# A change to a kernel

A Trainium2 kernel in Tile. Each change is traced through the code before it is run; then its result is given, and at the end why.

## The inputs

From the reference program:

~~~python
D_MODEL = 1024
BATCH = 1
SEQ = 256
DEPTH = 1
HEAD_DIM = 64
N_HEADS_FOX = 8
N_HEADS_MOBA = 8
FOX_WIDTH = N_HEADS_FOX * HEAD_DIM
MOBA_WIDTH = N_HEADS_MOBA * HEAD_DIM
MIX_WIDTH = FOX_WIDTH + MOBA_WIDTH
IN_WIDTH = 3 * FOX_WIDTH + 3 * MOBA_WIDTH + N_HEADS_FOX
Q_BLOCK = 128
MOBA_BLOCK = 256
MOBA_TOPK = 3
MOBA_Q_CHUNK = 64
NUM_BUCKETS = 32
MAX_DISTANCE = 128
N_EXPERTS = 32
TOP_K = 4
D_EXPERT = D_MODEL
SWIGLU_LIMIT = 7.0
SWIGLU_ALPHA = 1.702
EXPERT_ROW_BLOCK = 128
RMS_EPS = 1e-6
D_FF = 2816
F_GROUPS = 4
F_GROUP_CH = 128
F_WIDTH = F_GROUPS * F_GROUP_CH
DA_HEADS = 4
DA_HEAD_DIM = 64
DA_V_DIM = 2 * DA_HEAD_DIM
QK_WIDTH = DA_HEADS * 2 * DA_HEAD_DIM
V_WIDTH = DA_HEADS * DA_V_DIM
GATE_WIDTH = 2 * D_MODEL
IN_WIDTH_2 = F_WIDTH + 2 * QK_WIDTH + V_WIDTH + GATE_WIDTH
REL_BUCKETS = 32
REL_MAX_DIST = 128
NORM_EPS = 1e-6
SUBLN_EPS = 1e-5
_drawn_inputs = setup_inputs
def setup_inputs(seed=0):
    out = dict(first_inputs(seed))
    for name, value in second_inputs(seed + 1).items():
        if name != "x":
            out[name + "_2"] = value
    return out
def setup_inputs(seed=0):
    import zlib
    import numpy as np
    out = dict(_drawn_inputs(seed))
    spreads = {}
    factors = {'g_post_ffn': 3.39,
     'b_router': 2.841,
     'b_gate_up': 8.0,
     'b_down': 8.0,
     'ffn1_norm_2': 6.884,
     'mix_norm_2': 4.402,
     'lambda_q2_2': 37.52,
     'lambda_k2_2': 200.0,
     'subln_g_2': 179.325,
     'ffn2_norm_2': 29.562,
     'final_norm_2': 22.516,
     'rel_bias_2': 7.101,
     'lambda_k1_2': 4.118}
    for name, (base, spread) in spreads.items():
        noise = np.random.default_rng([zlib.crc32(name.encode()), seed]).standard_normal(out[name].shape)
        drawn = base * np.exp(spread * noise) if base else spread * noise
        out[name] = jnp.asarray(drawn.astype(out[name].dtype))
    for name, factor in factors.items():
        out[name] = (out[name] * factor).astype(out[name].dtype)
    return out
~~~

## The kernel

This version passes the check below. Parts that the changes do not touch are left out, as marked.

~~~python
import numpy as np
from contextlib import ExitStack
import concourse.bass as bass
import concourse.tile as tile
from concourse import mybir
import concourse._compat as _compat
def _quiet(msg, *args, **kwargs):
    pass
_compat.warn_once_per_call_stack = _quiet
_compat.log.warn_once_per_call_stack = _quiet
try:
    bass.log.warn_once_per_call_stack = _quiet
# ... lines 13 to 16 left out
BF = mybir.dt.bfloat16
# ... lines 18 to 22 left out
PSUM = bass.MemoryType.PSUM
AX = mybir.AxisListType
T, D, KD = 256, 1024, 8
NE, SL = 32, 64
# ... lines 27 to 39 left out
def _consts():
    p = np.arange(128)
    ident = np.eye(128)
# ... lines 43 to 50 left out
    c1 = np.concatenate([ident, ones, iota, sel3, sel4], axis=1).astype(np.float32)
# ... lines 52 to 78 left out
def build(tc, A, out, dbg=None):
# ... lines 80 to 83 left out
    keep = ctx.enter_context(tc.tile_pool(name="keep", bufs=1))
# ... lines 85 to 101 left out
    ident, ones, iota, sel3 = c1[:, 0:128], c1[:, 128:256], c1[:, 256:384], c1[:, 384:416]
    sel4 = c1[:, 416:424]
    def V(name, j=None):
        a, b = _V[name]
        return vecs[:, a:b] if j is None else vecs[:, a + j:a + j + 1]
# ... lines 107 to 109 left out
    for n, js in (("ada", (0,)), ("win", (0,)), ("ada", (1,)), ("win", (1,)), ("ada", (2, 3)), ("small", ()),
                  ("win", (2, 5)), ("bexp", ()), ("ada", (4,)), ("win", (3,)), ("ada", (5, 6)), ("win", (4,)),
                  ("ada", (7,)), ("wout", (0,)), ("ada", (8, 9)), ("wout", (1,)), ("ada", (10, 11))):
        for j in js:
# ... lines 114 to 118 left out
    for e in range(NE):
        for j in range(4):
            add(("gu", e, j), A["w_gate_up"][e, 256 * j:256 * j + 256, :].rearrange("(k p) f -> p k f", p=128))
        for j in range(2):
            add(("dn", e, j), A["w_down"][e, 512 * j:512 * j + 512, :].rearrange("(k p) f -> p k f", p=128))
    def plan_ffn(n):
        for c in range(11):
            add((n, "gu", c), A[n + "_gu"][c])
            if c % 2 == 0:
                k0 = 2 * c
                nk = min(4, NFF - k0)
                add((n, "dn", c // 2), A[n + "_wd"][128 * k0:128 * (k0 + nk), :].rearrange("(k p) f -> p k f", p=128),
# ... lines 131 to 142 left out
    tiles = {}
    state = {"issued": 0, "done": {}}
    first2 = index["ffn1", "gu", 0]
    last_e = index["gu", NE - 1, 0]
    second_e = index["dn", 1, 0]
    def fill():
        while state["issued"] < len(plan):
            i = state["issued"]
            key, src, cols, parts = plan[i]
            if src is None:
# ... lines 153 to 155 left out
            free = [(state["done"].get(c, 0) if c is not None else -1, r, n)
                    for r, rg in enumerate(rings[:1 if i >= first2 else 2 if i >= last_e else 4 if i >= second_e else 5])
                    for n, c in enumerate(rg["slots"]) if c is None or c in state["done"]]
            if not free:
                return
            _, r, n = min(free)
# ... lines 162 to 176 left out
    def chunk(key):
        return tiles[index[key]]
    def release(key):
        i = index[key]
        tiles.pop(i)
        state["done"][i] = len(state["done"])
        fill()
    def split(pool, src, shape, tag, bufs, pattern=None):
        hi = pool.tile(shape, F32R, name=tag + "h", bufs=bufs)
        lo = pool.tile(shape, F32R, name=tag + "l", bufs=bufs)
        nc.scalar.activation(hi, src, AF.Copy)
        nc.vector.tensor_tensor(lo, src, hi.bitcast(F32), op=OP.subtract)
        return hi, lo
    class Stream:
# ... lines 191 to 193 left out
        def _make(self, n, eng=None):
            while self.made < min(n, len(self.pieces)):
# ... lines 196 to 198 left out
                src = view(chunk(key) if key else None)
# ... lines 200 to 206 left out
                nc.scalar.activation(dh, src, AF.Copy)
                (eng or nc.vector).tensor_tensor(dl, src, dh.bitcast(F32), op=OP.subtract)
                if last:
                    release(key)
                self.t[self.made] = (hi, lo)
                self.made += 1
        def get(self):
            self._make(self.used + 1)
            self.used += 1
            return self.t.pop(self.used - 1)
        def ahead(self, n=None, eng=None):
            self._make(self.used + (self.bufs - 1 if n is None else n), eng)
# ... lines 219 to 247 left out
    pa = fa.enter_context(tc.tile_pool(name="pa", bufs=1, side="right"))
    fs = ExitStack()
    ps = fs.enter_context(tc.tile_pool(name="psa", bufs=2, space=PSUM))
# ... lines 251 to 277 left out
    for q in range(4):
        for key, cuts in ((("ada", q), (0, 2048, 3072, 4096)), (("win", 0), (1024 * q, 1024 * q + 1024)),
                          (("win", 1), (1024 * q, 1024 * q + 1024))):
            for a, b in zip(cuts, cuts[1:]):
                nc.sync.dma_start(chunk(key)[:, a:b], A[key[0]][key[1]][:, a:b])
# ... lines 283 to 292 left out
    def csb_half(c):
        p = ps.tile([128, 512], F32, name="mm")
        for i in range(4):
            nc.tensor.matmul(p[:, 128 * i:128 * i + 128], lhsT=sg[:, 4 * c + i:4 * c + i + 1].to_broadcast([128, 128]),
                             rhs=ident, start=True, stop=True, skip_group_check=True)
# ... lines 298 to 301 left out
    def ada_cols(j, i, col):
        w = chunk(("ada", j))[:, 2048 + 1024 * i:3072 + 1024 * i]
        nc.vector.tensor_tensor_reduce(out=w, in0=w, in1=csb, scale=1.0, scalar=0.0, op0=OP.mult, op1=OP.add,
                                       accum_out=mod[:, col:col + 1])
        if i == 1:
            release(("ada", j))
    ada_row = {}
    def ada_rows(j, r, tag="sc"):
        w = chunk(("ada", j))
# ... lines 311 to 316 left out
        if r == 0:
            ada_row[0] = pa.tile([128, 256], F32, name="row", bufs=1)
            nc.scalar.activation(ada_row[0], p, AF.Copy)
        else:
            nc.vector.tensor_add(ada_row[0], ada_row[0], p)
    def ada_sum(n, dst, b, row=None, tag="sc", bufs=2):
        row = ada_row.pop(0) if row is None else row
# ... lines 324 to 339 left out
    rs = rstd_of(pa, pss, D, 1e-6, newton)
# ... lines 341 to 350 left out
    first = [ps.tile([128, 2, T], F32, name="vv", bufs=2) for _ in range(2)]
    first += [ps.tile([128, 2, T], F32, name="mm") for _ in range(2)]
    def first_products(n, k):
        wh, wl = ws.get()
# ... lines 355 to 371 left out
    def high(k):
        ht[k] = pa.tile([128, T], F32, name="sq", bufs=3)
        nc.scalar.activation(ht[k], xr[:, k], AF.Identity, bias=mod[:, k:k + 1], scale=gm[:, k:k + 1])
        nc.scalar.activation(hh[:, k], ht[k], AF.Copy)
    def low(k):
        (nc.gpsimd if k else nc.vector).tensor_tensor(hl[:, k], ht.pop(k), hh[:, k].bitcast(F32), op=OP.subtract)
    def ahead(n):
        ws.ahead(min(n, 16 - ws.used))
    P = first_products
    seq = [(normed, k) for k in range(4)] + [(scale, 0), (shift, 0), (high, 0), (low, 0), (ahead, 1), (scale, 1),
                                             (high, 1), (low, 1), (ahead, 2)]
    seq += [(normed, k) for k in range(4, 8)] + [(ahead, 4), (P, 0, 0)]
    for q in range(4):
# ... lines 385 to 391 left out
        seq += [(P, 0, k + 1), (P, 1, k), (P, 1, k + 1), (ahead, 4)]
# ... lines 393 to 399 left out
    def moba_table():
# ... lines 401 to 407 left out
        nc.sync.dma_start(tbd[:, :, :].rearrange("p h c -> h p c"), tb[:, None, :].to_broadcast([8, 16, 384]))
# ... lines 409 to 413 left out
    def moba_mask(i):
        b = biasM[:, 2 * i:2 * i + 2]
        nc.gpsimd.tensor_tensor(b, b, mask[:, None, :].to_broadcast([128, 2, T]), op=OP.add)
# ... lines 417 to 422 left out
    def proj_tile(st, p, bh, bl, kk=KD, ahead=True):
        for h in range(kk // 4):
            wh, wl = st.get()
# ... lines 426 to 429 left out
            if ahead:
                st.ahead()
    def proj_tok(st, p, bh, bl, between=None):
        for k in range(KD):
            if between:
                between(k)
            wh, wl = st.get()
# ... lines 437 to 439 left out
            st.ahead()
        return p
    bg = keep.tile([128, 3072], BF, name="bg")
    def expert_bias(i):
        b = chunk(("bexp",)) if i < 8 else None
        s, r = zip(*((slice(384 * j, 384 * j + 384), rest[:, 384 * (j % 4):384 * (j % 4) + 384])
                     for j in (i, i - 1, i - 3)))
        if i < 8:
            nc.scalar.activation(bg[0:96, s[0]], b[0:96, s[0]], AF.Copy)
            nc.gpsimd.tensor_tensor(r[0][0:64], b[0:64, s[0]], bg[0:64, s[0]], op=OP.subtract)
        if 1 <= i < 9:
            nc.scalar.activation(bg[0:64, s[1]], r[1][0:64], AF.Copy)
            nc.gpsimd.tensor_tensor(r[1][0:32], r[1][0:32], bg[0:32, s[1]], op=OP.subtract)
        if i >= 3:
            nc.vector.tensor_copy(bg[0:32, s[2]], r[2][0:32])
        if i == 7:
            release(("bexp",))
    def q_tile(n, j):
        p = ps.tile([128, T], F32, name="mm")
        proj_tile(ws, p, hh, hl)
        nc.scalar.activation(qT[n][:, j], p, AF.Copy, scale=0.125)
# ... lines 461 to 465 left out
    for j in range(2):
        nc.vector.tensor_copy(kT["a"][:, 2 * j:2 * j + 2], first[2 + j])
        nc.scalar.activation(qT["a"][:, 2 * j:2 * j + 2], first[j], AF.Copy, scale=0.125)
    for j in range(4):
        nc.gpsimd.tensor_copy(wf[:, :, 8 * j:8 * j + 8], wf8)
    ws.ahead()
# ... lines 472 to 474 left out
    az = pa.tile([32, T], F32, name="sq", bufs=3)
# ... lines 476 to 479 left out
    nc.vector.scalar_tensor_tensor(az, z, -1.0, z, op0=OP.mult, op1=OP.max)
    nc.scalar.activation(az, az, AF.Exp, scale=-1.0)
    nc.vector.tensor_scalar(az, az, 1.0, None, op0=OP.add)
    nc.scalar.activation(az, az, AF.Ln)
    nc.vector.scalar_tensor_tensor(z, z, 0.0, az, op0=OP.min, op1=OP.subtract)
    def cum_of(hd):
        cum[hd] = pf8.tile([32, T], F32R, name="cumS", bufs=2)
        nc.scalar.activation(cum[hd], cum["A"], AF.Copy, scale=sel32[0:32, hd:hd + 1])
    def forget_a():
        p = ps.tile([128, 2, 32], F32, name="sc", bufs=2)
        for tt in range(2):
            nc.tensor.transpose(p[:, tt], z[:, 128 * tt:128 * tt + 128], ident[0:32, 0:32])
        nc.vector.tensor_copy(lfT, p)
    def forget_b():
# ... lines 494 to 500 left out
        nc.scalar.activation(hi, pc, AF.Copy)
# ... lines 502 to 507 left out
    def between(k):
        if k == 3:
            forget_a()
        if k == 5:
            forget_b()
        if k:
            expert_bias(k - 1)
    for tt, p in enumerate(proj_tok(ws, [ps.tile([128, 512], F32, name="mm") for _ in range(2)], hh, hl, between)):
        nc.vector.tensor_copy(vt["a"][:, tt], p)
    PT = {}
# ... lines 518 to 551 left out
    def trans(h):
        s, _ = PT[h]
        pt = ps.tile([128, 384], F32, name="pt", bufs=1)
        for i in range(3):
            nc.tensor.transpose(pt[:, 128 * i:128 * i + 128], s[:, 128 * i:128 * i + 128], ident)
        st_[h] = pa.tile([128, 384], F32, name="st", bufs=2)
        if h % 2 or h > 7:
            nc.scalar.activation(st_[h], pt, AF.Copy)
        else:
            nc.vector.tensor_copy(st_[h], pt)
    def pv(h):
        n, hd = head(h)
        _, sm = PT.pop(h)
# ... lines 565 to 578 left out
    def mixT(j, tag="sc", bufs=2):
        _, mx = pmix.pop(j)
        pt = ps.tile([128, T], F32, name=tag, bufs=bufs)
        for i in range(2):
            nc.tensor.transpose(pt[:, 128 * i:128 * i + 128], mx[:, i], ident)
        nc.scalar.activation(mh[:, j], pt, AF.Copy)
        nc.vector.tensor_tensor(ml[:, j], pt, mh[:, j].bitcast(F32), op=OP.subtract)
    proj_out("b")
    for h in range(8):
# ... lines 588 to 598 left out
        j = {1: 4, 3: 5, 4: 6, 6: 7}.get(h)
# ... lines 600 to 602 left out
        if h == 0:
            pvb = [ps.tile([128, 512], F32, name="vv", bufs=2) for _ in range(2)]
        if h < 2:
            for k in range(4 * h, 4 * h + 4):
                if k == 4 * h + 2:
                    soft(h)
                wh, wl = ws.get()
# ... lines 610 to 612 left out
                ws.ahead()
# ... lines 614 to 637 left out
    def out_products(n):
        for _ in range(n):
            k, c, tt = units.pop(0)
            if tt == 0:
                piece[c] = ws.get()
# ... lines 643 to 645 left out
            if tt == 1:
                ws.ahead()
# ... lines 648 to 660 left out
    def along(dst, col, tag="sc", bufs=2, cs=(0, 1)):
        for c in cs:
            p = ps.tile([128, 512], F32, name=tag, bufs=bufs)
            for i in range(4):
                nc.tensor.matmul(p[:, 128 * i:128 * i + 128], lhsT=col[:, 4 * c + i:4 * c + i + 1].to_broadcast(
                    [128, 128]), rhs=ident, start=True, stop=True, skip_group_check=True)
            if dst[0] is None or c and dst[1] is None:
                dst[c] = p
            elif len(dst) == 2:
                nc.scalar.activation(dst[c], p, AF.Copy)
            else:
                for i in range(2):
                    nc.scalar.activation(dst[2 * c + i], p[:, 256 * i:256 * i + 256], AF.Copy)
# ... lines 674 to 683 left out
    for h in range(8, 17):
# ... lines 685 to 694 left out
        out_products({8: 2, 9: 2, 11: 2, 13: 2, 16: 2}.get(h, 4))
        j = {9: 3, 11: 4, 13: 5, 15: 6}.get(h)
# ... lines 697 to 707 left out
        if h == 13:
            gtmb = pa.tile([128, D], F32, name="csb")
        if h in (13, 14):
            along([gtmb[:, 0:512], gtmb[:, 512:1024]], gtm, cs=(h - 13,))
        if h == 14:
            lgc = pa.tile([128, NE], F32, name="lgc")
            p = ps.tile([128, NE], F32, name="sc", bufs=2)
            for k in range(KD):
                nc.tensor.matmul(p, lhsT=mod[:, 24 + k:25 + k].to_broadcast([128, 128]), rhs=wr[:, k], start=(k == 0),
                                 stop=(k == KD - 1))
            nc.vector.tensor_add(lgc, p, V("b_router"))
        if h == 15:
            xt = pa.tile([128, 2, D], F32, name="qkb")
# ... lines 721 to 741 left out
    def ada_last(r, i):
        w = chunk(("ada", 10 + r))
# ... lines 744 to 747 left out
        if i:
            release(("ada", 10 + r))
# ... lines 750 to 765 left out
    h2t = keep.tile([128, 2, D], F32, name="bias8")
# ... lines 767 to 773 left out
    def turned(tt, src):
        for c in range(2):
            p = flip[tt, c] = ps.tile([128, 4, 128], F32, name=("mm", "vv")[tt], bufs=2)
            for i in range(4):
                k = 4 * c + i
                nc.tensor.transpose(p[:, i], src[:, tt, 128 * k:128 * k + 128], ident)
    def taken(tt, eng):
        for c in range(2):
            d, p = xT[:, 4 * c:4 * c + 4, 128 * tt:128 * tt + 128], flip.pop((tt, c))
            if eng[c] == "a":
                nc.scalar.activation(d, p, AF.Copy)
# ... lines 785 to 794 left out
    gfb = [pa.tile([128, 256], F32, name="mix", bufs=4) for _ in range(4)]
# ... lines 796 to 849 left out
    rows = [pa.tile([128, 256], F32, name="sq", bufs=3) for _ in range(2)]
    for i in range(2):
        nc.scalar.activation(rows[i], pa_[:, 256 * i:256 * i + 256], AF.Copy)
# ... lines 853 to 876 left out
    for tt in range(2):
        nc.vector.tensor_scalar(S0[:, tt], iota[:, 0:SL], posm[:, tt, 0:1], None, op0=OP.is_equal)
# ... lines 879 to 901 left out
    xe = pe.tile([128, 4, 128], F32, name="xe", bufs=2)
    nc.scalar.activation(xe, p, AF.Copy)
    fs.close()
    ps = fm.enter_context(tc.tile_pool(name="pse", bufs=1, space=PSUM, reuse_waits="tile"))
    big = ExitStack()
    pacc = big.enter_context(tc.tile_pool(name="pacc", bufs=1, space=PSUM, side="right", reuse_waits="tile"))
    acc2 = [pacc.tile([128, 2, T], F32, name=f"acc{i}") for i in range(4)]
    acc = [acc2[k // 2][:, k % 2] for k in range(KD)]
    sel = pe.tile([128, NE], BF, name="sel")
    nc.vector.tensor_copy(sel, sel3)
    def slots(e, r, pair=None, S=None):
        z, nb = ("z", 1) if r else ("", 2)
        po = posm[:, :, e]
        if r:
            po = pe.tile([128, 2], F32, name="poz")
            nc.vector.tensor_scalar(po, posm[:, :, e], float(-(32 + SL * r)), None, op0=OP.add)
        made, S = S, pe.tile([128, 2, SL], F32, name="S" + z, bufs=nb) if S is None else S
        if r or e % 2 == 0:
            pair = pe.tile([128, 2, 128], F32, name="Sg" + z, bufs=nb)
        c = slice(0, 128) if r else slice(SL * (e % 2), SL * (e % 2) + SL)
        for tt in range(2):
            if made is None:
                nc.vector.tensor_scalar(S[:, tt], iota[:, 0:SL], po[:, tt:tt + 1], None, op0=OP.is_equal)
# ... lines 925 to 941 stand in the diff
            nc.tensor.transpose(p[:, 128 * tt:128 * tt + 128], Sg[:, tt], ident)
        s = (pool or pe).tile([128, T], F32, name="SgT" + ("z" if r else ""), bufs=1)
        nc.scalar.activation(s, p, AF.Copy)
        return s
    def again(src):
# ... lines 947 to 957 stand in the diff
                    for hf in range(2):
                        c = 1024 * i + 512 * hf
                        nc.tensor.matmul(p[64 * hf:64 * hf + 64], lhsT=lse, rhs=bg[0:96, c:c + 512], start=True,
                                         stop=False, skip_group_check=True)
                for kk in range(2):
                    k = 2 * j + kk
                    if r:
                        wk = again(A["w_gate_up"][e, 128 * k:128 * k + 128, 1024 * i:1024 * i + 1024])
                    else:
                        wk = w[:, kk, 1024 * i:1024 * i + 1024]
                    x = xe[:, k % 4, 64 * (k // 4):64 * (k // 4) + 64]
# ... lines 969 to 976 stand in the diff
        nc.scalar.activation(s, g, AF.Sigmoid, scale=1.702)
        nc.vector.tensor_mul(s, g, s)
        l = pe.tile([128, 512], F32, name="yz" if r else "lin", bufs=1)
        for c in (slice(0, 256), slice(256, 512)):
# ... lines 981 to 997 stand in the diff
            nc.tensor.matmul(py[64 * oh_:64 * oh_ + 64], lhsT=lse, rhs=bg[0:96, c:c + 512], start=True, stop=False,
                             skip_group_check=True)
        return py
    def down(e, py, at, r=0):
        for c in range(2):
            w = None if r else chunk(("dn", e, c)).rearrange("p (k f) -> p k f", k=4)
            for j in range(4):
                if r:
                    wk = again(A["w_down"][e, 512 * c + 128 * j:512 * c + 128 * j + 128, :])
                else:
                    wk = w[:, j]
                for oh_ in range(2):
                    nc.tensor.matmul(py[64 * oh_:64 * oh_ + 64], lhsT=at[:, j, 64 * c:64 * c + 64],
                                     rhs=wk[:, 512 * oh_:512 * oh_ + 512], start=False, stop=(c == 1 and j == 3),
                                     skip_group_check=True)
        if r:
# ... lines 1014 to 1021 stand in the diff
                nc.vector.tensor_copy(pair["y"][o:o + 64, c], py[0:64, c])
        else:
            nc.scalar.activation(pair["y"][o:o + 64, 0:512], py[0:64], AF.Copy)
        nc.vector.tensor_copy(pair["y"][o:o + 64, 512:1024], py[64:128])
    pair = {}
    def combine2(y, s, ks):
        for k in ks:
            nc.tensor.matmul(acc[k], lhsT=y[:, 128 * k:128 * k + 128], rhs=s, start=False, stop=False,
                             skip_group_check=True)
    def combine(y, s):
        for dd in range(4):
            for oh_ in range(2):
                nc.tensor.matmul(acc[4 * oh_ + dd], lhsT=y[64 * oh_:64 * oh_ + 64, 128 * dd:128 * dd + 128],
                                 rhs=s[64 * oh_:64 * oh_ + 64, :], start=False, stop=False, skip_group_check=True)
    def slots_q(e, n, shape, tag, g=None):
        po = pe.tile([128, 2], F32, name="poz", bufs=1)
        nc.vector.tensor_scalar(po, posm[:, :, e], -64.0, None, op0=OP.add)
        S = pe.tile(shape, F32, name=tag, bufs=1)
        for tt in range(2):
            nc.vector.tensor_scalar(S[:, tt, 0:32 * n].rearrange("p (g s) -> p g s", g=n),
                                    iota[:, None, 0:32].to_broadcast([128, n, 32]), po[:, tt:tt + 1],
                                    None if g is None else gate[:, tt, e:e + 1], op0=OP.is_equal,
                                    **({} if g is None else {"op1": OP.mult}))
        return S
    def gather_q(e, xe, p):
        S = slots_q(e, 1, [128, 2, SL], "Sz")
        for tt in range(2):
            for g in range(4):
                nc.tensor.matmul(p[32 * g:32 * g + 32, 0], lhsT=S[:, tt, 0:32], rhs=h2t[:, tt, T * g:T * g + T],
                                 start=(tt == 0), stop=(tt == 1), skip_group_check=True)
        x = pe.tile([128, T], F32, name="SgTz", bufs=1)
        nc.scalar.activation(x, p[:, 0], AF.Copy)
# ... lines 1054 to 1060 stand in the diff
            for g in range(4):
                c = slice(512 * g, 512 * g + 512)
                if k < 0:
# ... lines 1064 to 1071 stand in the diff
        nc.vector.tensor_scalar(g, p[0:64], 7.0, None, op0=OP.min)
        s = pe.tile([128, 512], F32, name="sig", bufs=1)[0:64]
        nc.scalar.activation(s, g, AF.Sigmoid, scale=1.702)
# ... lines 1075 to 1080 stand in the diff
            nc.tensor.transpose(p[:, j], l[:, 128 * j:128 * j + 128], ident[0:64, 0:64])
        at = pe.tile([128, 4, 64], F32, name="aTq")
        nc.scalar.activation(at, p, AF.Copy)
        st = sgT(slots_q(e, 4, [128, 2, 128], "Sgz", 1), 1)
        p = ps.tile([128, 512], F32, name="rot", bufs=1)
        lse = sel[0:96, e:e + 1].to_broadcast([96, 32])
        for o in range(2):
            nc.tensor.matmul(p[64 * o:64 * o + 32], lhsT=lse, rhs=bg[0:96, 2048 + 512 * o:2560 + 512 * o], start=True,
                             stop=False, skip_group_check=True)
        for j in range(4):
            for o in range(2):
                for c in range(2):
                    w = chunk(("dn", e, c)).rearrange("p (k f) -> p k f", k=4)
                    g = 64 * o + 32 * c
                    nc.tensor.matmul(p[g:g + 32], lhsT=at[:, j, 32 * c:32 * c + 32],
                                     rhs=w[:, j, 512 * o:512 * o + 512], start=(c == 1 and j == 0), stop=(j == 3),
                                     skip_group_check=True)
        y = pe.tile([128, 512], F32, name="yz", bufs=1)
        nc.scalar.activation(y, p, AF.Copy)
        return y, st
    bias2 = keep2.tile([128, 4, 2, T], F32, name="bias2")
    bscr = {}
    def buckets():
        pk = pl8.tile([128, T], I32, name="pk")
        pq = pl8.tile([128, 2], I32, name="pq")
        nc.gpsimd.dma_start(pk, bass.AP(tensor=A["pos"].tensor, offset=A["pos"].offset, ap=[[0, 128], [1, T]]))
        nc.gpsimd.dma_start(pq, A["pos"].rearrange("(a p) -> p a", p=128))
        bscr["b"] = bucket = pl8.tile([128, 2, T], BF, name="bucket")
        def hl(t, shape, nm):
            parts = []
            for i, (op, by) in enumerate(((OP.arith_shift_right, 12), (OP.bitwise_and, 4095))):
                ti = pl8.tile([128, 512], I32, name="aTz")[:, 0:shape[1]]
                nc.vector.tensor_scalar(ti, t, by, None, op0=op)
                if nm == "pk":
                    tf = pe.tile([128, 512], F32, name=("sig", "lin")[i], bufs=1)[:, 0:T]
                else:
                    tf = pl8.tile(shape, F32, name=nm + str(i))
# ... lines 1118 to 1122 left out
        qh, ql = hl(pq, [128, 2], "pq")
        rel = pe.tile([128, 2, T], F32, name="glu", bufs=1)
        for a in range(2):
            r1 = pl8.tile([128, 512], F32, name="aTz")[:, 0:T]
# ... lines 1127 to 1129 left out
        n = pl8.tile([128, 2, T], F32, name="nrel")
# ... lines 1131 to 1136 left out
    def bias_step(b):
        m = pl8.tile([128, 2, T], U8, name="bm", bufs=1)
        nc.vector.tensor_scalar(m, bscr["b"], float(b), None, op0=OP.is_equal)
        for h in range(4):
            t0 = _V["rel_bias_2"][0] + 4 * b + h
            val = vecs[:, t0:t0 + 1]
            if b == 0:
                nc.vector.tensor_copy(bias2[:, h], val[:, :, None].to_broadcast([128, 2, T]))
            else:
                nc.vector.copy_predicated(bias2[:, h], m, val[:, :, None].to_broadcast([128, 2, T]))
# ... lines 1147 to 1149 left out
    def ffn_pieces(n):
        gu_, dn_ = [], []
        for t in range(NFF):
            gu_.append([((n, "gu", t // 2), lambda c, t=t, i=i, h=h: c.rearrange("p (k n) -> p k n", k=KD)[
                :, 4 * h:4 * h + 4, 256 * i + 128 * (t % 2):256 * i + 128 * (t % 2) + 128],
                t % 2 == 1 and i == 1 and h == 1) for i in range(2) for h in range(2)])
            dn_.append([((n, "dn", t // 4), lambda c, t=t, h=h: c[:, 1024 * (t % 4) + 512 * h:
# ... lines 1157 to 1172 left out
            nc.scalar.activation(gate[:, tt], lg[:, tt], AF.Exp, bias=nm2[:, tt:tt + 1])
            nc.vector.scalar_tensor_tensor(gate[:, tt], gate[:, tt], 1.0, mk[:, tt], op0=OP.mult, op1=OP.mult,
                                           accum_out=gs[:, tt:tt + 1])
        nc.vector.reciprocal(gs, gs)
        for tt in range(2):
            nc.vector.tensor_scalar(gate[:, tt], gate[:, tt], gs[:, tt:tt + 1], None, op0=OP.mult)
        dump("gate", gate)
    gates()
    S, Sg = slots(0, 0, None, S0)
    for i in range(4):
        nc.vector.memset(acc2[i], 0.0)
    def rounds():
        full = [ET.PE, ET.Activation, ET.DVE, ET.Pool]
        why = "a count of at most 256 tokens"
        v = nc.values_load(cnt[0:1, NE:NE + 1], engines=full, min_val=0, max_val=T,
                           skip_runtime_bounds_check_because=why)
        with tc.If(v > 32 + SL):
            for e in range(NE):
                v = nc.values_load(cnt[0:1, e:e + 1], engines=full, min_val=0, max_val=T,
                                   skip_runtime_bounds_check_because=why)
                with ExitStack() as st:
# ... lines 1194 to 1202 stand in the diff
        if e == 2:
            close_ring()
            pl8 = fm.enter_context(tc.tile_pool(name="pl8", bufs=1, side="right", reuse_waits="tile"))
            buckets()
        if e == NE - 1:
            close_ring()
            close_ring()
            pws = fw.enter_context(tc.tile_pool(name="pws", bufs=1, reuse_waits="tile"))
            ws = Stream(pws, pieces, 8)
        nxt = slots(e + 1, 0, Sg) if e + 1 < NE else None
        v = nc.values_load(cnt[0:1, e:e + 1], engines=[ET.PE, ET.Activation, ET.DVE], min_val=0, max_val=T,
# ... lines 1214 to 1259 stand in the diff
        if nxt:
            Sg = nxt[1]
        for _ in range(2):
            if steps and e >= 2:
                steps.pop(0)()
        if e == 21:
            rounds()
    nc.scalar.preload_act_table_set(LNEXP)
    pss = ps.tile([128, T], F32, name="rot", bufs=1)
    sums = []
    for k in range(KD):
        nc.tensor.matmul(acc[k], lhsT=pend[0][:, 128 * k:128 * k + 128], rhs=pend[1], start=False, stop=True,
                         skip_group_check=True)
        if k % 2:
            sq = pe.tile([128, 512], F32, name=("sig", "xe", "xe", "glu")[k // 2], bufs=1 + (1 < k < 6))[
                :, :].rearrange("p (i t) -> p i t", i=2)
            nc.scalar.activation(sq, acc2[k // 2], AF.Square)
            if 1 < k < KD - 1:
                nc.vector.tensor_add(sq, sq, sums)
            if k < KD - 1:
                sums = sq
# ... lines 1281 to 1284 left out
    ws.ahead(1)
    ws.ahead(2, nc.gpsimd)
    rs_y = keep.tile([128, KD, T], F32, name="bias8")[:, 0]
    v = pe.tile([128, 512], F32, name="lin", bufs=1)[:, 0:T]
    nc.vector.tensor_scalar(v, pss, 1.0 / D, 1e-6, op0=OP.mult, op1=OP.add)
    nc.scalar.activation(rs_y, v, AF.Ln)
    nc.scalar.activation(rs_y, rs_y, AF.Exp, scale=-0.5)
    ws.ahead(4, nc.gpsimd)
# ... lines 1293 to 1295 left out
    pb2 = fb.enter_context(tc.tile_pool(name="pb2", bufs=1, side="right", reuse_waits="tile"))
    pg = fb.enter_context(tc.tile_pool(name="pg", bufs=1, space=PSUM, reuse_waits="tile"))
    def begin(xh, xl, g, make_x, add, third):
        p = []
        pss = pg.tile([128, T], F32, name="ss", bufs=1)
        w = []
        sums = []
        def products(k):
            if k == 0:
                p[:] = [pg.tile([128, 2, T], F32, name="gu", bufs=3) for _ in range(2)]
            if k % 4 == 0:
                w[:] = [ws.get() for _ in range(4)]
# ... lines 1308 to 1311 left out
        def high(k):
            nc.scalar.activation(xh[:, k], xT[:, k], AF.Copy, scale=V(g, k))
        def low(*ks):
            for k in ks:
# ... lines 1316 to 1327 left out
        if add:
# ... lines 1329 to 1337 left out
            ws.ahead(6)
            square(4)
            ws.ahead(8)
            square(6)
            for k in range(KD):
                products(k)
                if k == 4:
                    ws.ahead(4)
                if k == 5:
                    sum_of(sums[0], True, True)
                    r = rstd_of(pb2, pss, D, 1e-6)
        else:
            for k in range(KD + 2):
                if k < KD:
                    make_x(k)
                    if k == 2:
                        ws.ahead(6)
# ... lines 1355 to 1367 left out
                if k in (5, 8):
                    ws.ahead(4)
            r = rstd_of(pb2, pss, D, 1e-6)
# ... lines 1371 to 1374 left out
    def ffn(n, g, make_x, add):
# ... lines 1376 to 1387 left out
        def gu(t):
            p = pg.tile([128, 2, T], F32, name="gu", bufs=3)
# ... lines 1390 to 1392 left out
        def evac(t, p):
            a = pf_.tile([128, 2, T], F32, name="a", bufs=2)
            nc.vector.tensor_tensor(a, p, r[:, None, :].to_broadcast([128, 2, T]), op=OP.mult)
# ... lines 1396 to 1399 left out
        def dn(ts):
            for h in range(2):
                w = [ws.get() for _ in ts]
                if len(ts) > 1 and h == 1:
                    ws.ahead(4)
# ... lines 1405 to 1409 left out
                if len(ts) == 1:
                    ws.ahead()
        ws.ahead()
        for t in range(2):
            evac(t, first[t])
        for t in range(2, NFF):
            gu(t)
            dn([t - 2])
        dn([NFF - 2, NFF - 1])
        fx.close()
        return pd
    def mixer(make_x):
# ... lines 1422 to 1429 left out
        dft = keep.tile([128, 1536], F32, name="bg")
# ... lines 1431 to 1433 left out
        held = [rings[1]["pool"].tile([128, 4096], F32, name=f"ring{i}") for i in range(2)]
# ... lines 1435 to 1439 left out
        def pt(evac):
            p = pg.tile([128, 2, T], F32, name="gu", bufs=3)[:, 0]
            proj_tile(ws, p, xh, xl)
            evac(p)
        def ptok(dst):
            p = [pg.tile([128, 512], F32, name="gu", bufs=3) for _ in range(2)]
            for tt, p in enumerate(proj_tok(ws, p, xh, xl)):
                nc.scalar.activation(dst[:, tt], p, AF.Copy, scale=rt[:, tt:tt + 1])
        att = {}
        def sc2(h, qt):
# ... lines 1450 to 1452 left out
            pps = [ps_.tile([128, T], F32, name="sc", bufs=2) for _ in range(2)]
# ... lines 1454 to 1470 left out
        def pa(h):
            p = ps_.tile([128, 2, T], F32, name="at", bufs=1)
            for qt in range(2):
                a = att.pop((h, qt))
                for kt in range(2):
                    nc.tensor.transpose(p[:, kt, 128 * qt:128 * qt + 128], a[:, 128 * kt:128 * kt + 128], ident)
            at_[h] = pmx.tile([128, 2, T], F32, name="atT", bufs=2)
            nc.scalar.activation(at_[h], p, AF.Copy)
        def pb(h):
            at = at_.pop(h)
            po = ps_.tile([128, T], F32, name="ot", bufs=1)
            for kt in range(2):
                nc.tensor.matmul(po, lhsT=v2[:, kt, 128 * h:128 * h + 128], rhs=at[:, kt], start=(kt == 0),
# ... lines 1484 to 1489 left out
        def pc(h):
            o, sq = o_.pop(h)
            po = pg.tile([128, T], F32, name="ss", bufs=1)
# ... lines 1493 to 1495 left out
            nc.scalar.activation(oh[:, h], o, AF.Copy)
# ... lines 1497 to 1499 left out
        def fa(g):
            c = dft
            p = ps_.tile([128, 2, T], F32, name="at", bufs=1)
# ... lines 1503 to 1508 left out
            nc.scalar.activation(at_[g], p, AF.Copy)
        def fb(g):
# ... lines 1511 to 1515 left out
            nc.scalar.activation(yh[:, g], po, AF.Copy)
# ... lines 1517 to 1541 left out
        prt = ps_.tile([128, 2, T], F32, name="at", bufs=1)
        for tt in range(2):
            nc.tensor.transpose(prt[:, tt, 0:128], r[:, 128 * tt:128 * tt + 128], ident)
# ... lines 1545 to 1566 left out
        def split_merged(nt):
            m = ms[nt]
            nc.scalar.activation(gh[:, nt], m[:, 0], AF.Copy)
            nc.gpsimd.tensor_tensor(gl[:, nt], m[:, 0], gh[:, nt].bitcast(F32), op=OP.subtract)
        for nt in range(KD):
            p = pg.tile([128, 2, T], F32, name="gu", bufs=3)
# ... lines 1573 to 1593 left out
    def out_proj(k):
        def second_half(t):
            wh, wl = ws.get()
# ... lines 1597 to 1599 left out
            ws.ahead()
        if k == 0:
            pp = [pg.tile([128, 2, T], F32, name="gu", bufs=3) for _ in range(2)]
            for t in range(4):
                po[t] = pp[t // 2][:, t % 2]
                wh, wl = ws.get()
# ... lines 1606 to 1608 left out
                ws.ahead()
# ... lines 1610 to 1615 left out
        elif 1 < k < 6:
            po[k + 2] = pg.tile([128, 2, T], F32, name="gu", bufs=3)[:, 0]
            proj_tile(ws, po[k + 2], gh, gl, KD, k < 5)
        elif k == 6:
            ws.ahead()
    pd = ffn("ffn2", "ffn2_norm_2", out_proj, True)
    nc.scalar.preload_act_table_set(LNEXP)
    xg = pb2.tile([128, KD, T], F32, name="big_h")
    xsq = pb2.tile([128, KD, T], F32, name="big_l")
    sums = []
    for k in range(KD):
        half_down(pd, k)
        if k % 2:
            sq = xsq[:, k - 1:k + 1]
            nc.scalar.activation(sq, xT[:, k - 1:k + 1], AF.Square)
            if k < KD - 1:
                nc.scalar.activation(xg[:, k], xT[:, k], AF.Copy, scale=V("final_norm_2", k))
# ... lines 1633 to 1635 left out
    pss = pg.tile([128, T], F32, name="ss", bufs=1)
# ... lines 1637 to 1640 left out
    rs = rstd_of(pb2, pss, D, 1e-6)
    for k in range(KD):
        if k in (1, 3, 5):
            nc.gpsimd.tensor_mul(xg[:, k], xg[:, k], rs)
        else:
            nc.vector.scalar_tensor_tensor(xg[:, k], xT[:, k], V("final_norm_2", k), rs, op0=OP.mult, op1=OP.mult)
    for c in (slice(0, 1), slice(1, 3), slice(3, 5), slice(5, 8)):
        nc.sync.dma_start(out[c].rearrange("k p t -> p k t"), xg[:, c])
# ... lines 1649 to 1662 left out
def _layout(inp):
    f = {k: np.asarray(v) for k, v in inp.items()}
    a = {}
    a["x"] = np.ascontiguousarray(f["x"][0].reshape(2, 128, D).transpose(1, 0, 2))
# ... lines 1667 to 1678 left out
    w = f["w_ada"][0].reshape(D, 48, 128)
# ... lines 1680 to 1689 left out
    a["wout"] = np.ascontiguousarray(f["w_out"][0].reshape(2, 4, 128, D).transpose(0, 2, 1, 3)).reshape(2, 128, 4096)
# ... lines 1691 to 1697 left out
    for n in ("ffn1", "ffn2"):
        g = f[n + "_wg_2"][0].reshape(D, 11, 1, 256)
        u = f[n + "_wu_2"][0].reshape(D, 11, 1, 256)
        a[n + "_gu"] = _colchunks(np.concatenate([g, u], axis=2).reshape(D, 2 * FF))
# ... lines 1702 to 1707 left out
def kernel(**inputs):
# ... lines 1709 to 1719 left out
    return np.ascontiguousarray(got.reshape(D, T).T).reshape(1, T, D)
~~~

## The check

Each version is built for the chip and then run in the instruction-level simulator with its race detector on. The run must end, and the outputs must be finite and agree with the reference within bounds. A version can fail by a data race, a semaphore race, a deadlock, NaN or inf, wrong values, a read of memory that it has not written, or a refusal by the build. The simulator fills memory that was never written with NaN and refuses most reads of bytes that still belong to an earlier tile. Tile gives a tile its slot at its first write; tiles of one tag take their slots in the order in which the code first writes them, while other ready work may be reordered; a deadlock over slots is found when the kernel is built.

## Change 1, to the kernel above

~~~diff
--- before.py
+++ after.py
@@ -925,17 +925,17 @@
             nc.vector.tensor_scalar(pair[:, tt, c], iota[:, c], po[:, tt:tt + 1], gate[:, tt, e:e + 1],
                                     op0=OP.is_equal, op1=OP.mult)
         return S, pair
-    def gather(S):
+    def gather(S, pool=None):
         p = ps.tile([128, 512], F32, name="rot", bufs=1)
         for tt in range(2):
             for h in range(2):
                 nc.tensor.matmul(p[64 * h:64 * h + 64], lhsT=S[:, tt], rhs=h2t[:, tt, 512 * h:512 * h + 512],
                                  start=(tt == 0), stop=(tt == 1), skip_group_check=True)
-        x = pe.tile([128, 512], F32, name="glu", bufs=1)
+        x = pool.tile([128, 512], F32, name="xg") if pool else pe.tile([128, 512], F32, name="glu", bufs=1)
         nc.scalar.activation(x, p, AF.Copy)
         return x
-    def gatherT(x, r=0):
-        return actT(x, pl8.tile([128, 4, 128], F32, name="xez") if r else pe.tile([128, 4, 128], F32, name="xe", bufs=2))
+    def gatherT(x, t, r=0):
+        return actT(x, pl8.tile([128, 4, 128], F32, name="xez") if r else t)
     def sgT(Sg, r=0, pool=None):
         p = ps.tile([128, T], F32, name="rot", bufs=1)
         for tt in range(2):
@@ -947,11 +947,9 @@
         w = pl8.tile([128, D], F32, name="wz", bufs=1)
         nc.gpsimd.dma_start(w, src)
         return w
-    def gate_up(e, xe, r=0, hook=None):
-        pg = ps.tile([128, 512], F32, name="h", bufs=3)
-        pl_ = ps.tile([128, 512], F32, name="h", bufs=3)
+    def gate_up(e, xe, pg, pl_, js, r=0):
         lse = sel[0:96, e:e + 1].to_broadcast([96, SL])
-        for j in range(4):
+        for j in js:
             w = None if r else chunk(("gu", e, j)).rearrange("p (k f) -> p k f", k=2)
             for i, p in enumerate((pg, pl_)):
                 if j == 0:
@@ -969,8 +967,7 @@
                     for hf in range(2):
                         nc.tensor.matmul(p[64 * hf:64 * hf + 64], lhsT=x, rhs=wk[:, 512 * hf:512 * hf + 512],
                                          start=False, stop=(k == KD - 1), skip_group_check=True)
-            if hook:
-                hook(j)
+    def act(pg, pl_, r=0):
         g = pe.tile([128, 512], F32, name="glu", bufs=1)
         nc.vector.tensor_scalar(g, pg, 7.0, None, op0=OP.min)
         s = pe.tile([128, 512], F32, name="sig", bufs=1)
@@ -981,17 +978,14 @@
             nc.vector.tensor_scalar(l[:, c], pl_[:, c], 7.0, -7.0, op0=OP.min, op1=OP.max)
             nc.vector.scalar_tensor_tensor(l[:, c], l[:, c], 1.0, s[:, c], op0=OP.add, op1=OP.mult)
         return l
-    def actT(a, t=None):
+    def actT(a, t):
         p = ps.tile([128, 4, 128], F32, name="rot", bufs=1)
         for j in range(4):
             nc.tensor.transpose(p[:, j], a[:, 128 * j:128 * j + 128], ident)
-        if t is None:
-            t = pe.tile([128, 4, 128], F32, name="aT", bufs=1)
         for j in (0, 2):
             nc.scalar.activation(t[:, j:j + 2], p[:, j:j + 2], AF.Copy)
         return t
-    def down_bias(e):
-        py = ps.tile([128, 512], F32, name="h", bufs=3)
+    def down_bias(e, py):
         lse = sel[0:96, e:e + 1].to_broadcast([96, SL])
         for oh_ in range(2):
             c = 2048 + 512 * oh_
@@ -1014,8 +1008,6 @@
             y = pe.tile([128, 512], F32, name="yz", bufs=1)
             nc.scalar.activation(y, py, AF.Copy)
             return y
-        if e % 2 == 0:
-            pair["y"] = pl8.tile([128, D], F32, name="wz", bufs=1) if e % 4 else pe.tile([128, D], F32, name="y", bufs=1)
         o = 64 * (e % 2)
         if e == NE - 1:
             for c in (slice(0, 128), slice(128, 512)):
@@ -1054,7 +1046,7 @@
         for c in range(2):
             nc.tensor.transpose(p[:, 1, 128 * c:128 * c + 128], x[:, 128 * c:128 * c + 128], ident)
         nc.scalar.activation(xe, p[:, 1], AF.Copy)
-    def gate_up_q(e, xe, p, ks):
+    def gate_up_q(e, x, p, ks):
         lse = sel[0:96, e:e + 1].to_broadcast([96, 32])
         for k in ks:
             w = chunk(("gu", e, max(k, 0) // 2)).rearrange("p (k f) -> p k f", k=2)
@@ -1064,8 +1056,7 @@
                     nc.tensor.matmul(p[32 * g:32 * g + 32], lhsT=lse, rhs=bg[0:96, c], start=True, stop=False,
                                      skip_group_check=True)
                 else:
-                    x = 128 * (k % 2) + 32 * (k // 2)
-                    nc.tensor.matmul(p[32 * g:32 * g + 32], lhsT=xe[:, x:x + 32], rhs=w[:, k % 2, c], start=False,
+                    nc.tensor.matmul(p[32 * g:32 * g + 32], lhsT=x(k), rhs=w[:, k % 2, c], start=False,
                                      stop=(k == KD - 1), skip_group_check=True)
     def act_q(p, l):
         g = pe.tile([128, 512], F32, name="glu", bufs=1)[0:64]
@@ -1075,6 +1066,31 @@
         nc.vector.tensor_scalar(l, p[64:128], 7.0, -7.0, op0=OP.min, op1=OP.max)
         nc.vector.scalar_tensor_tensor(l, l, 1.0, g, op0=OP.add, op1=OP.mult)
         nc.vector.tensor_mul(l, l, s)
+    def down_s(e, at, py):
+        lse = sel[0:96, e:e + 1].to_broadcast([96, 32])
+        for g in range(4):
+            nc.tensor.matmul(py[32 * g:32 * g + 32, 0:T], lhsT=lse, rhs=bg[0:96, 2048 + T * g:2048 + T * g + T],
+                             start=True, stop=False, skip_group_check=True)
+        l = yield
+        p = ps.tile([128, 4, 64], F32, name="rot", bufs=1)
+        for j in range(4):
+            nc.tensor.transpose(p[:, j], l[:, 128 * j:128 * j + 128], ident[0:64, 0:64])
+        nc.scalar.activation(at[:, :, 0:64], p, AF.Copy)
+        for c in range(2):
+            w = chunk(("dn", e, c)).rearrange("p (k f) -> p k f", k=4)
+            for j in range(4):
+                for g in range(4):
+                    nc.tensor.matmul(py[32 * g:32 * g + 32, 0:T], lhsT=at[:, j, 32 * c:32 * c + 32],
+                                     rhs=w[:, j, T * g:T * g + T], start=False, stop=(c == 1 and j == 3),
+                                     skip_group_check=True)
+        o = 64 * (e % 2)
+        for g in range(4):
+            d, q = pair["y"][o:o + 32, T * g:T * g + T], py[32 * g:32 * g + 32, 0:T]
+            if g % 2:
+                nc.vector.tensor_copy(d, q)
+            else:
+                nc.scalar.activation(d, q, AF.Copy)
+        yield
     def down_q(e, l):
         p = ps.tile([128, 4, 64], F32, name="rot", bufs=1)
         for j in range(4):
@@ -1194,9 +1210,13 @@
                     for r in range(1, 4):
                         st.enter_context(tc.If(v > 32 + SL * r))
                         S, Sz = slots(e, r)
-                        az = actT(gate_up(e, gatherT(gather(S), r), r),
+                        x = gatherT(gather(S), None, r)
+                        pg, pl_, py = (ps.tile([128, 512], F32, name="h", bufs=3) for _ in range(3))
+                        gate_up(e, x, pg, pl_, range(4), r)
+                        az = actT(act(pg, pl_, r),
                                   pl8.tile([128, 512], F32, name="aTz")[:, :].rearrange("p (a b) -> p a b", a=4))
-                        combine(down(e, down_bias(e), az, r), sgT(Sz, r))
+                        down_bias(e, py)
+                        combine(down(e, py, az, r), sgT(Sz, r))
     pend = None
     fw = ExitStack()
     for e in range(NE):
@@ -1214,46 +1234,61 @@
                            skip_runtime_bounds_check_because="a count of at most 256 tokens")
         xq = pe.tile([128, T], F32, name="xq")
         lq = pe.tile([64, 512], F32, name="lq")
-        ahead = {}
-        def further(ks):
-            if ks[0] < 0:
-                gather_q(e, xq, ps.tile([128, 2, T], F32, name="rot", bufs=1))
-            gate_up_q(e, xq, ahead["pq"], ks)
-        def hook(j):
-            if j == 0 and e % 2:
-                ahead["SgT"] = sgT(Sg, 0, pl8 if e % 4 == 3 else None)
-            if j == 1 and nxt and e > 2:
-                ahead["x"] = gather(nxt[0])
-            if j == 2 and nxt and e > 2:
-                ahead["xe"] = gatherT(ahead["x"])
-            if j == (2 if e > 2 else 0):
-                ahead["pq"] = ps.tile([128, 512], F32, name="h", bufs=3)
-            if e > 2 and j == 2:
+        at = pe.tile([128, 4, 128], F32, name="aT", bufs=1)
+        xn = pe.tile([128, 4, 128], F32, name="xe", bufs=2) if nxt else None
+        pl_, pg, pq = (ps.tile([128, 512], F32, name="h", bufs=3) for _ in range(3))
+        if e % 2 == 0:
+            pair["y"] = pl8.tile([128, D], F32, name="wz", bufs=1) if e % 4 else pe.tile([128, D], F32, name="y", bufs=1)
+            nc.gpsimd.memset(pair["y"], 0.0)
+        else:
+            turned_ = sgT(Sg, 0, pl8 if e % 4 == 3 else None)
+        def few(k):
+            return xe[:, k % 4, 64 * (k // 4):64 * (k // 4) + 32]
+        def further(k):
+            return xq[:, 128 * (k % 2) + 32 * (k // 2):128 * (k % 2) + 32 * (k // 2) + 32]
+        for js in ((0,), (1,), (2,)) if e < 3 else ((0, 1, 2),):
+            ks = range(2 * js[0] - (js[0] == 0), 2 * js[-1] + 2)
+            with tc.If(v > 32) as many:
+                gate_up(e, xe, pg, pl_, js)
                 with tc.If(v > SL):
-                    further(range(-1, 6))
-                for c in range(3):
-                    release(("gu", e, c))
-            if e < 3 and j < 3:
-                with tc.If(v > SL):
-                    further(range(-1 if j == 0 else 2 * j, 2 * j + 2))
+                    if js[0] == 0:
+                        gather_q(e, xq, ps.tile([128, 2, T], F32, name="rot", bufs=1))
+                    gate_up_q(e, further, pq, ks)
+            with many.Else():
+                gate_up_q(e, few, pg, ks)
+            for j in js:
                 release(("gu", e, j))
-        a = gate_up(e, xe, 0, hook)
+        x = gather(nxt[0], pl8 if e > 2 else None) if nxt else None
         if e < 3:
-            ahead["x"] = gather(nxt[0])
-        xe = ahead.get("xe")
-        if pend is not None:
-            combine2(*pend, range(4) if e % 2 == 0 else range(4, 8))
-        py = down_bias(e)
-        at = actT(a)
-        if e < 3:
-            xe = gatherT(ahead["x"])
-        down(e, py, at)
+            gatherT(x, xn)
+        def between():
+            if e > 2 and nxt:
+                gatherT(x, xn)
+            if pend is not None:
+                combine2(*pend, range(4) if e % 2 == 0 else range(4, 8))
+        with tc.If(v > 32) as many:
+            gate_up(e, xe, pg, pl_, (3,))
+            a = act(pg, pl_)
+            between()
+            py = ps.tile([128, 512], F32, name="h", bufs=3)
+            down_bias(e, py)
+            actT(a, at)
+            down(e, py, at)
+            with tc.If(v > SL):
+                gate_up_q(e, further, pq, range(6, 8))
+                act_q(pq, lq)
+                combine(*down_q(e, lq))
+        with many.Else():
+            gate_up_q(e, few, pg, range(6, 8))
+            l = pe.tile([128, 512], F32, name="lin", bufs=1)[0:64]
+            act_q(pg, l)
+            between()
+            d = down_s(e, at, ps.tile([128, 512], F32, name="h", bufs=3))
+            next(d)
+            d.send(l)
         if e % 2:
-            pend = pair["y"], ahead["SgT"]
-        with tc.If(v > SL):
-            further(range(6, 8))
-            act_q(ahead["pq"], lq)
-            combine(*down_q(e, lq))
+            pend = pair["y"], turned_
+        xe = xn
         release(("gu", e, 3))
         for j in range(2):
             release(("dn", e, j))
~~~

### Trace

1. The hunks, in order.
- `gather`: optional pool; `x` becomes SBUF tag "xg" in `pl8` for e > 2, 2 KiB a partition.
- `gatherT`: destination passed in.
- `gate_up`: PSUM tiles `pg`, `pl_` and the list `js` are passed in; the hook goes; `act` is split off.
- `actT`, `down_bias`: tiles passed in.
- `down`: the allocation of `pair["y"]` leaves.
- `gate_up_q`: `lhsT` comes from a function `x(k)`.
- `down_s`: new path for at most 32 tokens; touches "rot", "h", `at`, `pair["y"]`.
- `rounds`: `pg, pl_, py` come from tag "h" (3 slots) before use.
- Expert loop: `at`, `xn`, `pl_, pg, pq` are made at the top; `nc.gpsimd.memset(pair["y"], 0.0)` is new; If/Else on `v > 32`.

2. Engines of the branch. The load of `v` lists `engines=[ET.PE, ET.Activation, ET.DVE]`. The Pool memset lies outside every If. The branch bodies (`gate_up`, `act`, `act_q`, `down_s`, `actT`, `combine2`) use only tensor, scalar and vector; `again`, with its gpsimd DMA, runs only for r > 0 in `rounds`, which loads with `full`. The memset target is SBUF, legal for Pool. No engine is missing.

3. Chunk lifetime. `release(("gu", e, j))` for j in 0..2 follows both branches. The last If uses `chunk(("gu", e, 3))` through `gate_up(..., (3,))` and `gate_up_q(..., range(6, 8))` with 6 // 2 = 7 // 2 = 3, and it is released afterwards. For e < 3: js = (0,) gives ks = range(-1, 2), (1,) gives range(2, 4), (2,) gives range(4, 6). For e ≥ 3: range(-1, 6). Each k maps to a chunk still held. `gather_q` runs only for `js[0] == 0`, once.

4. PSUM tag "h", first trip, e = 0. Three slots; tiles `pl_`, `pg`, `pq`. Written in order: `pg` (i = 0, j = 0), `pl_`, then `pq` in the nested If. All three slots are held. In the last If, `py` is a fourth tile. It needs a slot whose tile is dead. `pl_` is last read in `act(pg, pl_)`, before `down_bias(e, py)`, and the Else does not touch it. `pg` is read again in the Else by `act_q(pg, l)`; `pq` is read after `down`. So `pl_` is the only candidate in the If, and its accesses all precede `py`'s first write. In the Else the `down_s` tile follows `act_q(pg, l)`, and no older tile is used after it. Does a tile made outside a block free its slot inside the block? The earlier code used these tiles outside the Ifs; the Trainium skill does not say. No printed line makes a cycle: every wait points back in program order.

5. "h" in `rounds`. `pg`, `pl_`, `py` take three slots, written in the order of creation, all inside one If. The tiles of expert 21 are finished before `rounds()`. Closed by count.

6. The few path, gate and up. `few(k)` is `xe[:, k % 4, 64*(k//4) : +32]`, the first 32 of the 64 slots that `gate_up` reads. k = 5 gives `xe[:, 1, 64:96]`. Output `pg[32g:32g+32]` holds columns 512g of the 2048: g = 0, 1 are gate, g = 2, 3 linear, which matches `act_q` (`p[0:64]`, `p[64:128]`). The bias matmul has `start=True` per quadrant. The Trainium skill, "PSUM — Partial Sum Buffer", states that the start flag clears bits over the bank for the written quadrants only, so the four groups are independent. The same runtime `v` selects the branch in all Ifs, so a group opened in one Else continues in the next Else. All 128 partitions of `pg` are written before `act_q`.

7. `act_q(pg, l)` operands. `l` is "lin"[0:64]; `g`, `s` also start at partition 0; `p[64:128]` is the single PSUM input of a `tensor_scalar`. Two-input ops have both SBUF inputs in quadrant 0. Legal.

8. `down_s` layout. `l` row 32c + slot, column f is feature 512c + f. The transpose gives `p[:, j]` = [feature 128j + i, 32c + slot], copied to `at[:, :, 0:64]`. `lhsT=at[:, j, 32c:32c+32]` meets `w[:, j]` of chunk ("dn", e, c), rows 512c + 128j: matching. `py[32g:32g+32, 0:256]` is output columns 256g, with bias `bg[:, 2048 + 256g]`. Only columns 0:64 of `at` are read, and those were just written. The generator runs the bias on `next(d)` and the rest on `d.send(l)`, stopping at the last `yield`.

9. Evacuation of `py`. ACT reads quadrants 0 and 2, DVE reads 1 and 3 of one bank. The same page states that different quadrants of a bank may be accessed together, and Tile tracks one tile's accesses. Destinations: e = 0 rows 0:32, e = 1 rows 64:96, both quadrant starts, disjoint column ranges.

10. Rows 32:64 and 96:128 of `pair["y"]`. The few path never writes them, yet `combine2` reads all 128 rows as `lhsT`. Never-written bytes would be NaN, and 0 × NaN is NaN. The memset covers the whole tile at even e, before either expert writes. The matching `Sg` columns are `is_equal` results, zero for slots ≥ count when `v` ≤ 32. Closed by the memset.

11. Slot of `pair["y"]`. e = 0 "y", e = 2 "wz", e = 4 "y". The tile of e = 0 is read by `combine2` at e = 2 (k 0..3) and e = 3 (k 4..7), so the memset at e = 4 waits on PE work of e = 3, earlier in the program. The "wz" tile of e = 2 is read at e = 4 and 5, rewritten at e = 6. At `rounds()` after e = 21, `pend` is the "y" tile of e = 20; the "wz" tile of e = 18 was last read at e = 21. "SgT" alternates likewise: `pe` at e = 1, 5, `pl8` at e = 3, 7, each read over the next two trips. The final `pend` is e = 30 "wz" with the e = 31 `turned_`.

12. `xn`, "xe" with 2 slots. For e < 3 it is written outside the Ifs while `xe` still serves j = 3: two live tiles, two slots. For e > 2 `between()` writes it in both branches, so the next trip always reads written bytes. The slot it takes held the `xe` of e − 1, dead. At e = 31 `xn` is None and unused.

13. `x` of `gather`. For e < 3 it has tag "glu" (1 slot) and `gatherT` reads it before `act` writes `g`. For e > 2 it is read after `act`, where "glu" would cycle; the tag "xg" avoids that. Growth is 2 KiB in `pl8`, opened after `close_ring()`; the total cannot be formed.

14. "rot" (1 slot): `sgT`, `gather_q`, `gather`, `actT`, `down_s`, `down_q` each evacuate before the next use. `combine2` is traced in both branches but runs once, onto the zero-set `acc` with `start=False`.

15. Weighing. No printed line gives a race, a slot cycle or a wrong index. The residual risk is slot handover of "h" inside If/Else (step 4), a possible build-time deadlock, then SBUF space. The riskiest new access is the read of unwritten rows of `pair["y"]` in `combine2`, closed by `nc.gpsimd.memset(pair["y"], 0.0)`. The version is expected to pass.

Verdict before the run: it passes the check (chance of passing: 62 in 100).

### Result

The version deadlocked.

~~~text
DeadlockException: Deadlock detected!
Tile h_2389 (needed by I-2390, InstMatmult from kernel.py::992) is waiting for a slot of tag 'h' (without tag= or offset=, a tile's tag is its name) of pool 'pse' (bufs=3); all of that tag's slots are held by h_2236, h_2237, h_2238.
If the tiles on a line above must be live at the same time, raise bufs= for their tag or give some of them another tag.
  line 1751, in kernel: with tile.TileContext(nc) as tc:
~~~

## Trying a fix

Steps 4 and 15 named this risk. `h_2389`, needed by `I-2390` in `down_bias`, is `py`; the holders `h_2236`, `h_2237`, `h_2238` fit `pl_`, `pg`, `pq`. `pl_` likely keeps its slot until If/Else ends. The Else tile has the same slip, so both branches need the dead `pl_`.

~~~diff
--- before.py
+++ after.py
@@ -1271,8 +1271,7 @@
             a = act(pg, pl_)
             between()
-            py = ps.tile([128, 512], F32, name="h", bufs=3)
-            down_bias(e, py)
+            down_bias(e, pl_)
             actT(a, at)
-            down(e, py, at)
+            down(e, pl_, at)
             with tc.If(v > SL):
                 gate_up_q(e, further, pq, range(6, 8))
@@ -1284,5 +1283,5 @@
             act_q(pg, l)
             between()
-            d = down_s(e, at, ps.tile([128, 512], F32, name="h", bufs=3))
+            d = down_s(e, at, pl_)
             next(d)
             d.send(l)
~~~

Outside `rounds`, each trip then has exactly three tiles of tag "h", so neither branch asks for a fourth slot. In the If, `act` has finished reading `pl_` before the down bias, and Tile orders that write after the reads; `start=True` restarts each quadrant. The few path leaves `pl_` unused until `down_s`. No PSUM is added. The remaining risks are a further slot held across a branch, such as "rot" or "xe", and the 2 KiB of "xg" in `pl8`. Chance of passing: 77 in 100.

The patched version passed the check.

The pass confirms that three tiles of tag "h" suffice once `pl_` takes the down output; it was not run on a chip. It cures the fault and keeps both paths of the change, at no extra PSUM. The Else hunk was not tested alone. "so both branches need the dead `pl_`" is too strong: in the If, `pg` is also finished after `act(pg, pl_)`, and in the Else it is finished after `act_q(pg, l)`, so it could serve as the down tile in either branch.

## Why change 1 failed

An If is scheduled as one unit. That `pl_`, `pg` and `pq`, used in the earlier Ifs as well as in this one, keep their slots until the whole If/Else ends is read from the message and from the run that passed. In the passing kernel `py = down_bias(e)` ran outside any If, so a finished tile's slot came free for it. That the Else allocation blocks the same way is likely, and was not run alone.

On a chip. The build stops while the instructions are being ordered, so no program exists and nothing reaches a chip.

The trace in hindsight. Step 4 stood at the fault. It counted `py` as a fourth tile on three slots and asked: "Does a tile made outside a block free its slot inside the block?" It left that open and closed on "No printed line makes a cycle", which is false. "every wait points back in program order" assumes that a slot is released right after the tile's last access. That holds in straight-line code, where the passing kernel allocated `py`, but not for a fourth tile first written inside a block that is scheduled whole.

Its line that the earlier code used these tiles outside the Ifs holds for `pg` and `pl_` only; the earlier `ahead["pq"]` was already used only inside Ifs. Its remark on the Else, "no older tile is used after it", is true, but taking it as proof of a free slot rests on the same assumption.

Step 15 named the handover as "a possible build-time deadlock" but ranked it below a pass, and its claim that no printed line gives "a slot cycle" is false. The patched version passed with the other steps' code unchanged.

To carry over. When a change moves a tile allocation inside a `tc.If` or `Else` block, count every tile of that tag first written before the block and used in it or after it as holding its slot for the whole block. If those plus the tiles made inside that are live at one time exceed `bufs`, expect a slot deadlock at build; tiles both made and finished inside can follow one another in a slot, as those of "rot" do with one slot.
